# A change to a kernel

A Trainium2 kernel in raw Bass. Each change is traced through the code before it is run; then its result is given, and at the end why.

## The inputs

From the reference program:

~~~python
D_MODEL = 1024
BATCH = 1
SEQ = 512
DEPTH = 1
CHUNK = 64
PLE_DIM = 256
SG_BLOCK = 128
SG_GROUPS = 4
SG_WIDTH = 512
SG_GROUP_CH = SG_WIDTH // SG_GROUPS
SB_HEADS = 8
SB_HEAD_DIM = 64
SB_WIDTH = SB_HEADS * SB_HEAD_DIM
SB_QBLOCK = 128
IN_SIZES = (SG_WIDTH, SG_WIDTH, SB_WIDTH, SB_WIDTH, SB_WIDTH, D_MODEL, D_MODEL)
IN_PROJ_WIDTH = 2 * SG_WIDTH + 3 * SB_WIDTH + 2 * D_MODEL
IN_SPLITS = (SG_WIDTH, 2 * SG_WIDTH, 2 * SG_WIDTH + SB_WIDTH, 2 * SG_WIDTH + 2 * SB_WIDTH,
             2 * SG_WIDTH + 3 * SB_WIDTH, 2 * SG_WIDTH + 3 * SB_WIDTH + D_MODEL)
N_EXPERTS = 64
N_GROUPS = 8
TOPK_GROUPS = 4
TOP_K = 8
EXPERT_FF = 256
SHARED_FF = 256
ROUTED_SCALE = 2.5
MOE_BLOCK = 128
LN_EPS = 1e-5
DEEPNORM_ALPHA = (2.0 * DEPTH) ** 0.25
DEEPNORM_BETA = (8.0 * DEPTH) ** -0.25
kernel_name = "hybrid_sgmlp_stickbreak_moe_deepnorm"
_drawn_inputs = setup_inputs
def setup_inputs(seed: int = 0) -> dict:
    key = jax.random.key(seed)
    ks = jax.random.split(key, 26)
    L = DEPTH
    D = D_MODEL
    def nrm(k, shape, scale):
        return jax.random.normal(k, shape, jnp.float32) * scale
    return {
        "x": nrm(ks[0], (BATCH, SEQ, D), 1.0),
        "p": nrm(ks[1], (DEPTH, BATCH, SEQ, PLE_DIM), 1.0),
        "ln_in_g": 1.0 + nrm(ks[2], (D,), 0.02),
        "ln_in_b": nrm(ks[3], (D,), 0.02),
        "w_in": nrm(ks[4], (L, D, IN_PROJ_WIDTH), D ** -0.5),
        "sg_ln_g": 1.0 + nrm(ks[5], (L, SG_WIDTH), 0.02),
        "sg_ln_b": nrm(ks[6], (L, SG_WIDTH), 0.02),
        "sg_w_s": nrm(ks[7], (L, SG_GROUPS, SG_BLOCK, SG_BLOCK), SG_BLOCK ** -0.5),
        "sg_b_s": 1.0 + nrm(ks[8], (L, SG_GROUPS, SG_BLOCK), 0.1),
        "w_branch_a": nrm(ks[9], (L, SG_WIDTH, D), SG_WIDTH ** -0.5),
        "w_branch_b": nrm(ks[10], (L, SB_WIDTH, D), SB_WIDTH ** -0.5),
        "w_out": nrm(ks[11], (L, D, D), D ** -0.5 * DEEPNORM_BETA),
        "ln1_g": 1.0 + nrm(ks[12], (L, D), 0.02),
        "ln1_b": nrm(ks[13], (L, D), 0.02),
        "router_w": nrm(ks[14], (L, D, N_EXPERTS), D ** -0.5),
        "router_bias": nrm(ks[15], (L, N_EXPERTS), 0.01),
        "moe_w_gate": nrm(ks[16], (L, N_EXPERTS, D, EXPERT_FF), D ** -0.5),
        "moe_w_up": nrm(ks[17], (L, N_EXPERTS, D, EXPERT_FF), D ** -0.5),
        "moe_w_down": nrm(ks[18], (L, N_EXPERTS, EXPERT_FF, D), EXPERT_FF ** -0.5 * DEEPNORM_BETA),
        "sh_w_gate": nrm(ks[19], (L, D, SHARED_FF), D ** -0.5),
        "sh_w_up": nrm(ks[20], (L, D, SHARED_FF), D ** -0.5),
        "sh_w_down": nrm(ks[21], (L, SHARED_FF, D), SHARED_FF ** -0.5 * DEEPNORM_BETA),
        "ple_w_proj": nrm(ks[22], (L, PLE_DIM, D), PLE_DIM ** -0.5 * DEEPNORM_BETA),
        "ple_w_gate": nrm(ks[23], (L, D, D), D ** -0.5),
        "ln2_g": 1.0 + nrm(ks[24], (L, D), 0.02),
        "ln2_b": nrm(ks[25], (L, D), 0.02),
    }
def setup_inputs(seed=0):
    import zlib
    import numpy as np
    out = dict(_drawn_inputs(seed))
    spreads = {}
    factors = {'sg_ln_g': 3.49, 'sg_ln_b': 3.434, 'ln2_g': 2.854, 'ln2_b': 2.807}
    for name, (base, spread) in spreads.items():
        noise = np.random.default_rng([zlib.crc32(name.encode()), seed]).standard_normal(out[name].shape)
        drawn = base * np.exp(spread * noise) if base else spread * noise
        out[name] = __import__('jax').numpy.asarray(drawn.astype(out[name].dtype))
    for name, factor in factors.items():
        out[name] = (out[name] * factor).astype(out[name].dtype)
    return out
~~~

## The kernel

This version passes the check below. Parts that the changes do not touch are left out, as marked.

~~~python
from contextlib import ExitStack
from dataclasses import dataclass
import concourse.bass as bass
from concourse import mybir
P = 128
D = 1024
SEQ = 512
NT = SEQ // P
KD = D // P
SG = 512
SGG = 4
HEADS = 8
HD = 64
# ... lines 14 to 44 left out
class Memory:
    def __init__(self, nc, base, cap):
        def at(name, shape, dtype, kib):
            return nc.alloc_sbuf_tensor_at(name, shape, dtype, offset=base + int(kib * KB))
# ... lines 49 to 52 left out
        self.act_lo = at("act_lo", [P, KD, SEQ], F32R, 96)
        self.shift_row = at("shift_row", [1, D], F32, 112)
        self.one_row = at("one_row", [1, P], F32, 120)
        self.qT = at("qT", [P, 4, SEQ], F32, 112)
        self.kT = at("kT", [P, 4, SEQ], F32, 120)
        self.ybT_hi = at("ybT_hi", [P, 4, SEQ], F32R, 112)
        self.ybT_lo = at("ybT_lo", [P, 4, SEQ], F32R, 168)
        self.vsb = at("vsb", [P, NT, 512], F32, 128)
        self.merged = at("merged", [P, KD, SEQ], F32, 136)
        self.merged_hi = at("merged_hi", [P, KD, SEQ], F32R, 120)
        self.merged_lo = at("merged_lo", [P, KD, SEQ], F32R, 136)
        self.uT = at("uT", [P, SGG, SEQ], F32, 136)
        self.v = at("v_rows", [P, NT, SG], F32, 144)
        self.yaT_hi = at("yaT_hi", [P, 4, SEQ], F32R, 152)
        self.yaT_lo = at("yaT_lo", [P, 4, SEQ], F32R, 160)
        self.x = at("x_rows", [P, NT, D], F32, 152)
        self.ln_g = at("ln_g", [P, D], F32, 168)
        self.ln_b = at("ln_b", [P, D], F32, 172)
# ... lines 71 to 77 stand in the diff
        self.sg_w = at("sg_w", [P, SGG, P], F32, 189)
        self.sg_g = at("sg_g", [P, SG], F32, 176)
        self.sg_bb = at("sg_bb", [P, SG], F32, 178)
        self.ident = at("ident", [P, P], F32, 201)
# ... lines 82 to 86 left out
        self.slots = at("slots", [P, SEQ + P], F32, 202.75)
        self.slots_odd = at("slots_odd", [P, SEQ], F16, 206.5)
# ... lines 89 to 140 left out
def set_constants(nc, m, pool, base_set, constants_set, cap):
    nc.gpsimd.memset(m.ones_bf[:], 1.0).then_inc(base_set, 1)
    nc.gpsimd.memset(m.one_row[:], 1.0).then_inc(base_set, 1)
    nc.gpsimd.memset(m.ident[:], 0.0).then_inc(base_set, 1)
# ... lines 145 to 175 left out
class NormSemaphores:
    def __init__(self, nc, ctx):
        def sem(name):
            return ctx.enter_context(nc.semaphore(f"norm_{name}"))
# ... lines 180 to 187 left out
class RowNorm:
    SPREAD = 5
    def __init__(self, nc, m, ps, s, banks=(0,)):
        self.nc, self.m, self.ps, self.s, self.banks = nc, m, ps, s, banks
        self.before = s.norms * NT
# ... lines 193 to 217 left out
    def chained(self, dve, ins):
        self.s.links += 1
        ins.then_inc(self.s.chain, 1)
        dve.wait_ge(self.s.chain, self.s.links)
# ... lines 222 to 233 left out
    def finish(self, dve, t):
        dve.wait_ge(self.s.rooted, self.before + t + 1)
        scale_and_shift(self.nc, self.m, lambda ins: self.chained(dve, ins), t).then_inc(self.s.stats_done, 1)
    def centre(self, act, t):
        m = self.m
        act.wait_ge(self.s.stats_done, self.before + t + 1)
        self.nc.scalar.activation(m.x[:, t], m.x[:, t], ACT.Identity, bias=m.nmr[:, t],
                                  scale=m.rstd[:, t]).then_inc(self.s.scaled, 1)
    def gain(self, dve, t):
# ... lines 243 to 246 left out
        self.nc.vector.tensor_tensor(m.x[:, t], m.x[:, t], m.ln_g[:], ALU.mult).then_inc(self.s.gained, 1)
# ... lines 248 to 253 left out
    def finish_on_vector(self, dve, t, spread=False):
# ... lines 255 to 258 left out
        nc.vector.scalar_tensor_tensor(out=m.x[:, t], in0=m.x[:, t], scalar=m.mv[:, t, 0:1], in1=m.ln_g[:],
                                       op0=ALU.subtract, op1=ALU.mult).then_inc(s.scaled, 1)
# ... lines 261 to 271 left out
        nc.vector.scalar_tensor_tensor(out=m.x[:, t], in0=m.x[:, t], scalar=m.rstd[:, t], in1=shift,
                                       op0=ALU.mult, op1=ALU.add).then_inc(s.normed, 1)
# ... lines 274 to 276 left out
    def turn(self, pe, t):
        b = self.banks[t % len(self.banks)]
        pe.wait_ge(self.s.normed, self.before + t + 1)
        if t >= len(self.banks):
            pe.wait_ge(self.s.lo_done, self.before + t + 1 - len(self.banks))
        for k in range(KD):
            last = self.nc.tensor.transpose(self.ps[:, b + k // 4, (k % 4) * P:(k % 4 + 1) * P],
                                            self.m.x[:, t, k::KD], self.m.ident[:])
        last.then_inc(self.s.turned, 1)
    def high_part(self, act, t):
        act.wait_ge(self.s.turned, self.before + t + 1)
        self.nc.scalar.activation(self.m.act_hi[:, :, t * P:(t + 1) * P], self.view(t),
                                  ACT.Copy).then_inc(self.s.hi_done, 1)
# ... lines 290 to 295 left out
def dense_pieces(a):
    def columns(w, k, c, half, order="(p k) n -> p k n"):
        rows = k // 2
        return w.rearrange(order, p=P)[:, half * rows:(half + 1) * rows, c * 512:(c + 1) * 512]
    w_in, w_a, w_b, w_out = a["w_in"][0], a["w_branch_a"][0], a["w_branch_b"][0], a["w_out"][0]
    pieces = []
# ... lines 302 to 309 left out
    for half in range(2):
# ... lines 311 to 313 left out
class WeightRing:
    def __init__(self, nc, m, ctx, tag, pieces, raw):
        self.nc, self.m, self.pieces, self.raw = nc, m, pieces, raw
        self.slots = len(raw)
        self.loaded = [ctx.enter_context(nc.semaphore(f"{tag}_loaded{i}")) for i in range(self.slots)]
        self.hi_split = ctx.enter_context(nc.semaphore(f"{tag}_hi_split"))
        self.lo_split = ctx.enter_context(nc.semaphore(f"{tag}_lo_split"))
        self.half_loaded, self.half_hi, self.half_lo = (ctx.enter_context(nc.semaphore(f"{tag}_half_{kind}"))
                                                        for kind in ("loaded", "hi", "lo"))
        self.freed = {}
    def load(self, sp, i):
        if i >= self.slots:
            sp.wait_ge(self.lo_split, i - self.slots + 1)
        dst = self.raw[i % self.slots].rearrange("p (k n) -> p k n", n=512)
        src = self.pieces[i]
        if not isinstance(src, tuple):
            sp.dma_start(dst, src).then_inc(self.loaded[i % self.slots], 16)
        else:
            sp.dma_start(dst[:, :, 0:FF], src[0]).then_inc(self.loaded[i % self.slots], 16)
            sp.dma_start(dst[:, :, FF:512], src[1]).then_inc(self.loaded[i % self.slots], 16)
    def loads_of(self, i):
        return 16 * sum(1 + isinstance(self.pieces[j], tuple) for j in range(i % self.slots, i + 1, self.slots))
    def split_hi(self, act, i):
        act.wait_ge(self.loaded[i % self.slots], self.loads_of(i))
        if i >= NSPLIT:
# ... lines 339 to 349 stand in the diff
        self.nc.scalar.activation(self.m.w_hi[:, 0, cols], self.raw[0][:, cols],
                                  ACT.Copy).then_inc(self.hi_split if half else self.half_hi, 1)
    def split_lo_half(self, dve, half):
        cols = slice(half * HC // 2, (half + 1) * HC // 2)
# ... lines 354 to 356 left out
    def split_lo(self, eng, i, unit=None):
        eng.wait_ge(self.hi_split, i + 1)
        (unit or self.nc.vector).tensor_tensor(self.m.w_lo[:, i % NSPLIT], self.raw[i % self.slots],
                                     self.m.w_hi[:, i % NSPLIT].bitcast(F32),
                                     ALU.subtract).then_inc(self.lo_split, 1)
# ... lines 362 to 371 left out
class Expert:
    def __init__(self, r, quad, q):
        quad, q = quad + q // 4, q % 4
        self.r, self.quad, self.q = r, quad, q
        self.e = 4 * quad + q
        self.b = q % 2
        self.it = r * NE + self.e
        self.turn4 = r * (NE // 4) + quad + 1
        self.turn2 = r * (NE // 2) + 2 * quad + q // 2 + 1
        self.down_turn = r * (NE // 2 - 1) + 2 * quad + q // 2 + 1
    def next(self, n):
        return Expert(self.r, self.quad, self.q + n)
class FirstExperts:
    def __init__(self, nc, m, ctx, a, acc_odd_dram):
        def sem(name):
            return ctx.enter_context(nc.semaphore(f"moe_{name}"))
# ... lines 388 to 392 left out
    def load_half(self, sp, x, half):
        rows = self.weights[half][bass.ds(x.e, 1)].rearrange("o (p k) n -> p o (k n)", p=P)
        sp.dma_start(self.m.gu_raw[:, 2 * x.b + half:2 * x.b + half + 1], rows).then_inc(self.gu_in[x.b][half], 16)
# ... lines 396 to 404 left out
class MergedParts:
    def __init__(self, nc, m, ctx):
        self.nc, self.m = nc, m
        self.hi_done, self.lo_done, self.rows_in = (
            ctx.enter_context(nc.semaphore(f"merged_{n}")) for n in ("hi_done", "lo_done", "rows_in"))
    def high_part(self, act, c, merged, count):
        act.wait_ge(merged, count)
        self.nc.scalar.activation(self.m.merged_hi[:, c], self.m.merged[:, c], ACT.Copy).then_inc(self.hi_done, 1)
# ... lines 413 to 417 left out
def mix_stage(nc, m, ps, stack, norm_semaphores, a, h0, ring, merged_parts, CAP):
    MAIN, SIDE, Z, TURN, YB = (0, 1), 2, (3, 4), (5, 6), 7
    SGT = 3
    FIRST_UNITS = (0, 1, 2, 7)
    NPAIRS = NT * HEADS // 2
    def sem(name):
        return stack.enter_context(nc.semaphore(f"mix_{name}"))
    half_used, projected, gelu_out, copied = sem("half_used"), sem("projected"), sem("gelu_out"), sem("copied")
# ... lines 426 to 431 left out
    z_ready, neg_ready, sig_ready, a_ready = sem("z_ready"), sem("neg_ready"), sem("sig_ready"), sem("a_ready")
    neg_masked, pos_masked = sem("neg_masked"), sem("pos_masked")
    a_turned, aT_ready, av_done = sem("a_turned"), sem("aT_ready"), sem("av_done")
    yb_hi, yb_lo = sem("yb_hi"), sem("yb_lo")
    gate_sum, branch_sum, gate_ready, merged = sem("gate_sum"), sem("branch_sum"), sem("gate_ready"), sem("merged")
    chain, base_set, constants_set = sem("chain"), sem("base_set"), sem("constants_set")
    norm = RowNorm(nc, m, ps, norm_semaphores, banks=(3, 5))
    for c in range(5):
        ring.freed[2 * c], ring.freed[2 * c + 1] = (half_used, c + 1), (projected, 4 * c + 4)
# ... lines 441 to 454 stand in the diff
        def load_rows(t):
# ... lines 456 to 463 stand in the diff
        sp.dma_start(m.sg_w[:], a["sg_w_s"][0].rearrange("g i j -> i g j")).then_inc(small_in, 16)
        norm.store(sp, 0, h0)
# ... lines 466 to 480 left out
    def gpsimd(pool):
# ... lines 482 to 485 left out
        for s in range(NT * HEADS):
            n = width(s)
            pool.wait_ge(neg_ready, s + 1)
            keep_past(m.sig_neg[:, s % 2, n - P:n], 1.0).then_inc(neg_masked, 1)
            pool.wait_ge(sig_ready, s + 1)
            keep_past(m.sig_pos[s % 4][:, n - P:n], 0.0).then_inc(pos_masked, 1)
    def tensor(pe):
        def unit_start(u):
# ... lines 494 to 497 left out
            elif u - 2 >= 8:
                pe.wait_ge(copied, u - 2 - 8 + 1)
# ... lines 500 to 517 left out
        def first_unit(between):
            for i in range(2):
                w_hi, w_lo = ring.hi(i), ring.lo(i)
                rows = [(m.act_hi[:, 4 * i + k, 0:P], m.act_lo[:, 4 * i + k, 0:P]) for k in range(4)]
# ... lines 522 to 594 left out
        def gate_part(g, part):
            j, f = divmod(g, 4)
            cols = slice(f * P, (f + 1) * P)
            bank = MAIN[g % 2]
            i = 10 + 3 * j + part // 2
            if part == 0:
                if g < 2:
                    pe.wait_ge(copied, 12 - 1 + g)
                else:
                    pe.wait_ge(gate_ready, g - 1)
            if f == 0 and part % 2 == 0:
                ring.ready(pe, i)
            for k in (2 * (part % 2), 2 * (part % 2) + 1):
                kk = 4 * (part // 2) + k
                last = product3(nc, ps[:, bank], ring.hi(i)[:, k, cols], ring.lo(i)[:, k, cols],
                                m.act_hi[:, kk], m.act_lo[:, kk], kk == 0, kk == KD - 1)
            if part == 1 and f == 3:
                last.then_inc(half_used, 1)
            if part < 3:
                return
            last.then_inc(gate_sum, 1)
            i += 1
            if f == 0:
                ring.ready(pe, i)
            if g >= 1:
                pe.wait_ge(merged, g)
            else:
                pe.wait_ge(ya_lo, NT)
            y_hi, y_lo = (m.yaT_hi, m.yaT_lo) if j < 2 else (m.ybT_hi, m.ybT_lo)
            if g == 8:
                pe.wait_ge(yb_lo, NT)
            for k in range(4):
                last = product3(nc, ps[:, SIDE], ring.hi(i)[:, k, cols], ring.lo(i)[:, k, cols],
                                y_hi[:, k], y_lo[:, k], k == 0, k == 3)
# ... lines 629 to 650 stand in the diff
            pe.wait_ge(aT_ready, 2 * p + 2)
            if j == 0 and qb:
                pe.wait_ge(yb_lo, qb)
            for c in range(qb + 1):
# ... lines 655 to 675 stand in the diff
                gate_part(g, part)
    def turned_view(bank):
        return ps[:, bank].rearrange("p (k n) -> p k n", n=P)
    def scalar(act):
# ... lines 680 to 688 left out
        ring.split_hi(act, 1)
        norm.high_part(act, 1)
        norm.deviate(act, 2)
        ring.split_hi(act, 2)
# ... lines 693 to 704 left out
        for t in range(NT):
            act.wait_ge(v_stats, t + 1)
            v = m.v[:, t]
            nc.scalar.activation(v, v, ACT.Identity, bias=m.nmr[:, t], scale=m.rstd[:, t]).then_inc(v_scaled, 1)
        ring.split_hi(act, 4)
        ring.split_hi(act, 5)
        for f in range(4):
            gelu(4 + f, m.uT[:, f])
            if f >= 2:
                ring.split_hi(act, 4 + f)
        def high_ya(t):
            act.wait_ge(ya_ready, t + 1)
            nc.scalar.activation(m.yaT_hi[:, :, t * P:(t + 1) * P], m.uT[:, :, t * P:(t + 1) * P],
                                 ACT.Copy).then_inc(ya_hi, 1)
        ring.split_hi(act, 8)
        ring.split_hi(act, 9)
        high_ya(0)
        high_ya(1)
        ring.split_hi(act, 10)
        high_ya(2)
        high_ya(3)
        ring.split_hi(act, 11)
        nc.scalar.activation(m.peak[:], m.eps[:], ACT.Sigmoid)
        ring.split_hi(act, 12)
        def gate(g):
            act.wait_ge(gate_sum, g + 1)
            if g >= 2:
                act.wait_ge(merged, g - 1)
            nc.scalar.activation(m.gate[:, g % 2], ps[:, MAIN[g % 2]], ACT.Sigmoid).then_inc(gate_ready, 1)
# ... lines 734 to 766 stand in the diff
                ring.split_hi(act, i)
            merged_parts.high_part(act, g - 8, merged, g + 1)
    def vector(dve):
        done = [0]
        def chained(ins):
            done[0] += 1
            ins.then_inc(chain, 1)
            dve.wait_ge(chain, done[0])
        def rows_statistics(t):
            dve.wait_ge(norm_semaphores.rows_in[t], 16)
            norm.statistics(dve, t)
# ... lines 778 to 786 stand in the diff
        rows_statistics(2)
        norm.finish_on_vector(dve, 2)
        rows_statistics(3)
# ... lines 790 to 792 left out
        ring.split_lo(dve, 2)
        ring.split_lo(dve, 3)
        for t in range(NT):
            dve.wait_ge(gelu_out, t + 1)
            chained(nc.vector.bn_stats(m.stats[:, t, 0], m.v[:, t]))
            nc.vector.bn_aggr(m.mv[:, t], m.stats[:, t, 0:1]).then_inc(v_moments, 1)
        for t in range(NT):
            dve.wait_ge(v_rooted, t + 1)
            scale_and_shift(nc, m, chained, t).then_inc(v_stats, 1)
        dve.wait_ge(sg_turned, 1)
        chained(nc.vector.tensor_copy(m.sg_wT[:], ps[:, SGT].rearrange("p (g n) -> p g n", n=P)))
        nc.vector.memset(m.sg_wT[HD:P, :, 0:HD], 0.0).then_inc(sg_w_ready, 1)
# ... lines 805 to 811 left out
        def copy_out(u, dst):
            dve.wait_ge(projected, u + 1)
            nc.vector.tensor_copy(dst, ps[:, MAIN[u % 2]]).then_inc(copied, 1)
        def gate_u(t):
# ... lines 816 to 819 left out
            nc.vector.tensor_tensor(y, y, mixed.rearrange("p (g i) -> p g i", i=P), ALU.mult).then_inc(ya_ready, 1)
# ... lines 821 to 835 left out
        copy_out(14, m.kT[:, 2])
        low_ya(0)
        low_ya(1)
        ring.split_lo(dve, 10)
        copy_out(15, m.kT[:, 3])
        low_ya(2)
        low_ya(3)
        ring.split_lo(dve, 11)
        for t in range(NT):
            copy_out(16 + t, m.vsb[:, t])
        ring.split_lo(dve, 12)
        for b in range(2):
            last = nc.vector.memset(m.stick[:, b, P:SEQ + 1:P], 1.0)
        chained(last)
        def merge(g):
            j, f = divmod(g, 4)
            rows = m.merged[:, 4 * (j % 2) + f]
            dve.wait_ge(gate_ready, g + 1)
            dve.wait_ge(branch_sum, g + 1)
            gate = m.gate[:, g % 2]
            if j < 2:
                nc.vector.tensor_tensor(rows, gate, ps[:, SIDE], ALU.mult).then_inc(merged, 1)
            else:
                chained(nc.vector.tensor_tensor(gate, gate, ps[:, SIDE], ALU.mult))
                nc.vector.tensor_tensor(rows, rows, gate, ALU.add).then_inc(merged, 1)
        def low_yb(qb):
            dve.wait_ge(yb_hi, qb + 1)
# ... lines 863 to 886 stand in the diff
                ring.split_lo(dve, i)
            merged_parts.low_part(dve, g - 8)
    return Stage(sync, tensor, scalar, vector, gpsimd)
def out_stage(nc, m, ps, stack, norm_semaphores, a, h0, h1, ring, merged_parts, routing, early):
    MAIN = (7, 2)
    FIRST = DENSE_PIECES - 4
    def sem(name):
        return stack.enter_context(nc.semaphore(f"out_{name}"))
    summed, added = sem("summed"), sem("added")
    for half in range(2):
        ring.freed[FIRST + half], ring.freed[FIRST + 2 + half] = (summed, 2 * NT - 1), (summed, 2 * NT)
    norm = RowNorm(nc, m, ps, norm_semaphores, banks=(0, 3))
    routing.rows_stored = (norm_semaphores.rows_out, 16 * (norm.before + NT))
    routing.row_norm, routing.products_done = norm, (summed, 2 * NT)
# ... lines 901 to 949 left out
    def vector(dve):
        ring.split_lo(dve, FIRST + 3)
        dve.wait_ge(merged_parts.rows_in, 16 * NT)
        for t in range(NT):
            for c in range(2):
# ... lines 955 to 962 left out
                last = nc.vector.scalar_tensor_tensor(out=row, in0=row, scalar=ALPHA, in1=ps[:, MAIN[u % 2]],
                                                      op0=ALU.mult, op1=ALU.add).then_inc(added, 1)
# ... lines 965 to 981 left out
        early.store_zeros(pool)
        early.clear(pool, 1)
# ... lines 984 to 990 stand in the diff
    def __init__(self, nc, m, ps, ctx, a, ring, acc_dram, acc_odd_dram):
        def sem(name):
            return ctx.enter_context(nc.semaphore(f"route_{name}"))
        self.nc, self.m, self.ps, self.a, self.ring = nc, m, ps, a, ring
        self.acc, self.acc_odd = acc_dram, acc_odd_dram
        self.router_in, self.down_in = sem("router_in"), sem("down_in")
        self.router_hi, self.router_split, self.logits, self.logits_out, self.logits_turned, self.scored = (
            sem("router_hi"), sem("router_split"), sem("logits"), sem("logits_out"), sem("logits_turned"), sem("scored"))
        self.picked, self.counted, self.peak_ready = sem("picked"), sem("counted"), sem("peak_ready")
        self.weighed = sem("weighed")
        self.gu_sum, self.silu_out, self.h_ready = sem("gu_sum"), sem("silu_out"), sem("h_ready")
        self.turned, self.hT_ready, self.summed, self.acc_ready = (sem("turned"), sem("hT_ready"), sem("summed"),
# ... lines 1003 to 1021 left out
        nc, m, ps = self.nc, self.m, self.ps
# ... lines 1023 to 1027 left out
    def turn_scores(self, pe):
        nc, m, ps = self.nc, self.m, self.ps
        pe.wait_ge(self.logits_out, 1)
# ... lines 1031 to 1034 left out
    def gate_up(self, pe, t, begin=0, end=KD):
        nc, m, ps, ring = self.nc, self.m, self.ps, self.ring
        for kk in range(begin, end):
# ... lines 1038 to 1040 left out
            last = product3(nc, ps[:, self.MAIN[t]], m.act_hi[:, kk, t * P:(t + 1) * P],
# ... lines 1042 to 1045 left out
    def count(self, pe):
        nc, m, ps = self.nc, self.m, self.ps
# ... lines 1048 to 1052 left out
        for o in range(NT):
            last = nc.tensor.matmul(ps[:, self.POS, self.ALL], m.ones_bf[:], m.pick_bf[:, o],
                                    start=(o == 0), stop=(o == NT - 1))
# ... lines 1056 to 1066 stand in the diff
    def down(self, pe, t):
        nc, m, ps = self.nc, self.m, self.ps
        if t == 0:
            pe.wait_ge(self.down_in, 16)
        pe.wait_ge(self.hT_ready, t + 1)
        if t >= 2:
# ... lines 1073 to 1078 stand in the diff
                                        m.sh_down[:, j * D + c * 512:j * D + (c + 1) * 512],
                                        start=(j == 0), stop=(j == 1))
        last.then_inc(self.summed, 1)
# ... lines 1082 to 1086 left out
    def split_router_high(self, act):
        act.wait_ge(self.router_in, 32)
        self.nc.scalar.activation(self.m.r_hi[:], self.m.router[:], ACT.Copy).then_inc(self.router_hi, 1)
    def sigmoid(self, act):
        act.wait_ge(self.logits_turned, 1)
        self.nc.scalar.activation(self.m.score[:],
                                  self.ps[:, self.SCORE, 0:NT * NE].rearrange("p (t e) -> p t e", e=NE),
                                  ACT.Sigmoid).then_inc(self.scored, 1)
# ... lines 1095 to 1098 left out
    def copy_hT(self, act, t):
        act.wait_ge(self.turned, t + 1)
        self.nc.scalar.activation(self.m.sh_hT[:, :, t * P:(t + 1) * P],
                                  self.ps[:, self.TURN[t % 2], 0:2 * P].rearrange("p (j n) -> p j n", n=P),
                                  ACT.Copy).then_inc(self.hT_ready, 1)
    def chained(self, dve, ins):
        self.links += 1
        ins.then_inc(self.chain, 1)
        dve.wait_ge(self.chain, self.links)
# ... lines 1108 to 1112 left out
    def copy_logits(self, dve):
        nc, m = self.nc, self.m
        dve.wait_ge(self.logits, 1)
        nc.vector.tensor_copy(m.logit[0:NE, :], self.ps[0:NE, self.LOGIT]).then_inc(self.logits_out, 1)
    def pick(self, dve):
        nc, m = self.nc, self.m
        def chained(ins):
            self.chained(dve, ins)
# ... lines 1121 to 1154 left out
    def weigh(self, dve):
        nc, m = self.nc, self.m
        def chained(ins):
            self.chained(dve, ins)
# ... lines 1159 to 1166 left out
        for part in range(3):
# ... lines 1168 to 1173 left out
        nc, m, ps = self.nc, self.m, self.ps
# ... lines 1175 to 1185 left out
    def add_rows(self, dve, t):
        m, b = self.m, self.SUM[t]
        dve.wait_ge(self.summed, t + 1)
        rows = m.x[:, t].rearrange("p (c n) -> p c n", n=512)
        self.nc.vector.scalar_tensor_tensor(out=rows, in0=rows, scalar=ALPHA, in1=self.ps[:, b:b + 2],
                                            op0=ALU.mult, op1=ALU.add).then_inc(self.acc_ready, 1)
def experts_stage(nc, m, ps, stack, a, h1, acc_dram, acc_odd_dram, CAP, early, routing, embedding):
# ... lines 1193 to 1200 left out
    def sem(name):
        return stack.enter_context(nc.semaphore(f"moe_{name}"))
# ... lines 1203 to 1211 left out
    gu_sum, silu_out, h_ready = sem("gu_sum"), sem("silu_out"), sem("h_ready")
# ... lines 1213 to 1245 left out
    def sync(sp):
# ... lines 1247 to 1258 left out
        def body(r, first):
# ... lines 1260 to 1263 left out
            def step(x, at=99):
# ... lines 1265 to 1289 left out
    def tensor(pe):
# ... lines 1291 to 1311 left out
        def gate_up(x, half):
            if half == 0:
                pe.wait_ge(gu_lo, 2 * x.it + 2 + 2 * LEAD)
                pe.wait_ge(x_lo, x.it + 1 + LEAD)
                pe.wait_ge(h_ready, x.it - 1 + LEAD)
# ... lines 1317 to 1326 left out
        def turn_h(x):
            pe.wait_ge(h_ready, x.it + 1 + LEAD)
# ... lines 1329 to 1333 left out
        def down(x, bank=Y, halves=(0, 1)):
# ... lines 1335 to 1338 left out
            for c in halves:
                for j in range(2):
                    rows, cols = slice(j * CAP, (j + 1) * CAP), slice(j * D + c * 512, j * D + (c + 1) * 512)
# ... lines 1342 to 1345 left out
        def body(r, first):
# ... lines 1347 to 1351 left out
            def step(x, at=99):
# ... lines 1353 to 1383 left out
            all_experts(pe, r, step)
# ... lines 1385 to 1396 left out
        routing.turn_h(pe, 0)
        routing.turn_h(pe, 1)
# ... lines 1399 to 1405 stand in the diff
            locate_part(Expert(0, 0, q), WEIGHT_COLS + 8 * q, 3, located)
        routing.down(pe, 1)
        rounds(pe, body, embedding.tensor, late=True)
    def scalar(act):
        def split(x, half):
# ... lines 1411 to 1413 left out
            nc.scalar.activation(m.w_hi[:, 2 * x.b + half], m.gu_raw[:, 2 * x.b + half],
                                 ACT.Copy).then_inc(gu_hi, 1)
        def split_down(x, at=99):
# ... lines 1417 to 1421 left out
            nc.scalar.activation(m.dn_hi[:, x.b], down_raw(x, at), ACT.Copy).then_inc(dn_hi, 1)
        def split_x(x):
            act.wait_ge(x_turned, x.it + 1 + LEAD4)
            nc.scalar.activation(m.xgT_hi[:, x.b].rearrange("p (c n) -> p c n", c=2), x_banks(),
                                 ACT.Copy).then_inc(x_hi, 1)
# ... lines 1427 to 1429 left out
        def split_hT(x):
            act.wait_ge(h_turned, x.it + 1)
            nc.scalar.activation(m.hT_hi[:, x.b], ps[:, HT, 0:2 * CAP], ACT.Copy).then_inc(hT_hi, 1)
# ... lines 1433 to 1438 left out
        def put_list(x, at=99):
# ... lines 1440 to 1445 left out
        def scale_y(x, bank=Y):
            act.wait_ge(y_sum, x.it + 1 + LEAD)
            act.wait_ge(put[x.b], 16 * (x.turn2 - 1 + ZEROS[x.b]))
            nc.scalar.activation(m.y[x.b][0:CAP].rearrange("p (c n) -> p c n", n=512), ps[0:CAP, bank:bank + 2],
                                 ACT.Copy,
                                 scale=m.found[0:CAP, bass.ds(x.e, 1), 1:2].rearrange("p o c -> p (o c)")) \
              .then_inc(y_ready, 1)
        def body(r, first):
# ... lines 1454 to 1458 left out
            def step(x, at=99):
# ... lines 1460 to 1511 left out
    def vector(dve):
# ... lines 1513 to 1546 left out
        def split_down(x, at=99):
# ... lines 1548 to 1550 left out
        def split_x(x):
            dve.wait_ge(x_hi, x.it + 1)
            nc.vector.tensor_tensor(m.xgT_lo[:, x.b].rearrange("p (c n) -> p c n", c=2), x_banks(),
                                    m.xgT_hi[:, x.b].bitcast(F32).rearrange("p (c n) -> p c n", c=2),
                                    ALU.subtract).then_inc(x_lo, 1)
        def times_up(x):
            dve.wait_ge(silu_out, x.it + 1)
            nc.vector.tensor_tensor(m.h[0:CAP, x.b], m.silu[0:CAP, x.b], ps[0:CAP, GU[x.b], FF:2 * FF],
                                    ALU.mult).then_inc(h_ready, 1)
# ... lines 1560 to 1563 left out
        def body(r, first):
# ... lines 1565 to 1574 left out
            def step(x, at=99):
# ... lines 1576 to 1604 left out
        dve.sem_inc(h_ready, LEAD)
# ... lines 1606 to 1619 left out
        one_hot(Expert(0, 0, 1))
        find_rows()
        routing.times_up(dve, 3)
# ... lines 1623 to 1631 stand in the diff
        find(Expert(0, 0, 2))
        list_rows(Expert(0, 0, 2))
        find(Expert(0, 0, 3), SECOND_COLS)
# ... lines 1635 to 1638 left out
    def gpsimd(pool):
        last_token = pool.to_reg(SEQ - 1)
# ... lines 1641 to 1658 left out
        def body(r, first):
# ... lines 1660 to 1662 left out
            def step(x, at=99):
# ... lines 1664 to 1683 left out
class Embedding:
    MAIN, TURN, PT = (0, 1), (3, 5), (7, 0)
    def __init__(self, nc, m, ps, ctx, norm_semaphores, a, acc_dram, acc_odd_dram, out):
        def sem(name):
            return ctx.enter_context(nc.semaphore(f"ple_{name}"))
        self.nc, self.m, self.ps, self.a, self.norm_semaphores = nc, m, ps, a, norm_semaphores
        self.acc, self.out = (acc_dram, acc_odd_dram), out
        w = a["ple_w_gate"][0].rearrange("(p k) n -> p k n", p=P)
        self.ring = WeightRing(nc, m, ctx, "ple", [w[:, 4 * half:4 * half + 4, c * 512:(c + 1) * 512]
                                                   for c in range(2) for half in range(2)], m.ple_raw)
# ... lines 1694 to 1698 left out
        self.summed, self.gate_ready, self.gate_used, self.added = (sem("summed"), sem("gate_ready"),
                                                                    sem("gate_used"), sem("added"))
    def begin(self):
# ... lines 1702 to 1743 left out
    def tensor(self, pe):
        nc, m, ps, ring, MAIN = self.nc, self.m, self.ps, self.ring, self.MAIN
        def turn(t):
            pe.wait_ge(self.row_sum, t + 1)
            if t >= 2:
                pe.wait_ge(self.lo_done, t - 1)
            b = self.TURN[t % 2]
            for k in range(KD):
                last = nc.tensor.transpose(ps[:, b + k // 4, (k % 4) * P:(k % 4 + 1) * P], m.x[:, t, k::KD], m.ident[:])
            last.then_inc(self.turned, 1)
# ... lines 1754 to 1803 left out
        nc, m, ps, ring = self.nc, self.m, self.ps, self.ring
# ... lines 1805 to 1839 left out
        nc, m, ps, ring = self.nc, self.m, self.ps, self.ring
# ... lines 1841 to 1889 left out
        ps = ctx.enter_context(nc.psum_tensor("ps", [P, 8, 512], F32))
        norm = NormSemaphores(nc, ctx)
        ring = WeightRing(nc, m, ctx, "dense", dense_pieces(a), [m.raw[:, i] for i in range(NRAW)])
        merged_parts = MergedParts(nc, m, ctx)
        early = FirstExperts(nc, m, ctx, a, acc_odd_dram)
        routing = Routing(nc, m, ps, ctx, a, ring, acc_dram, acc_odd_dram)
# ... lines 1896 to 1944 left out
~~~

## The check

Each version is built for the chip and then run in the instruction-level simulator with its race detector on. The run must end, and the outputs must be finite and agree with the reference within bounds. A version can fail by a data race, a semaphore race, a deadlock, NaN or inf, wrong values, a read of memory that it has not written, or a refusal by the build. The simulator fills memory that was never written with NaN and refuses most reads of bytes that still belong to an earlier tile.

## Change 1, to the kernel above

~~~diff
--- before.py
+++ after.py
@@ -71,7 +71,7 @@
         self.sig_neg = at("sig_neg", [P, 2, 512], F32, 176)
         self.sig_pos = [at(f"sig_pos{i}", [P, 512], F32, kib) for i, kib in enumerate((180, 182, 197, 199))]
         self.stick = at("stick", [P, 2, 520], F32, 184)
-        self.aT = at("aT", [P, 2, 512], F32, 189)
+        self.aT = [at(f"aT{i}", [P, 2, 512], F32, kib) for i, kib in enumerate((189, 172))]
         self.gate = at("gate", [P, 2, 512], F32, 193)
         self.sg_wT = at("sg_wT", [P, SGG, P], F32, 197)
         self.sg_b = at("sg_b", [P, SGG * P], F32, 199)
@@ -339,11 +339,10 @@
             act.wait_ge(*self.freed[i - NSPLIT])
         self.nc.scalar.activation(self.m.w_hi[:, i % NSPLIT], self.raw[i % self.slots],
                                   ACT.Copy).then_inc(self.hi_split, 1)
-    def load_halves(self, sp):
+    def load_half(self, sp, half):
         dst = self.raw[0].rearrange("p (k n) -> p k n", n=512)
-        for half in range(2):
-            sp.dma_start(dst[:, 2 * half:2 * half + 2], self.pieces[0][:, 2 * half:2 * half + 2]) \
-              .then_inc(self.loaded[0] if half else self.half_loaded, 16)
+        sp.dma_start(dst[:, 2 * half:2 * half + 2], self.pieces[0][:, 2 * half:2 * half + 2]) \
+          .then_inc(self.loaded[0] if half else self.half_loaded, 16)
     def split_hi_half(self, act, half):
         cols = slice(half * HC // 2, (half + 1) * HC // 2)
         act.wait_ge(self.loaded[0] if half else self.half_loaded, 16)
@@ -441,14 +440,25 @@
     for j in range(4):
         ring.freed[10 + 3 * j] = (half_used, 5 + j + 1)
         ring.freed[11 + 3 * j], ring.freed[12 + 3 * j] = (gate_sum, 4 * j + 4), (branch_sum, 4 * j + 4)
-    SPLIT_AFTER_PAIR = {1: (13,), 6: (14,), 7: (15,), 8: (16,), 14: (17,), 15: (18, 19)}
+    SPLIT_IN_STEP = {0: (13,), 3: (14, 15), 4: (16,), 7: (17,)}
     SPLIT_AFTER_GATE = {10: (20,), 11: (21,), 12: (22,), 14: (23,), 15: (24,)}
     LAST_BEFORE_H0 = DENSE_PIECES - 6
     def width(s):
         return (s // HEADS + 1) * P
-    def block_done(p):
-        qb, last = divmod(p - 3, 4)
-        return qb if p >= 3 and last == 3 else None
+    NARROW = 2 * HEADS
+    NARROW_PAIRS = NARROW // 2
+    def columns(s):
+        begin = SEQ // 2 * (s // 2 % 2) if s < NARROW else 0
+        return slice(begin, begin + width(s))
+    STEPS = NPAIRS // 2
+    def z_bank(s):
+        return (Z if s < NARROW or s // 2 % 2 == 0 else TURN)[s % 2]
+    def turn_bank(s):
+        return (TURN if s < NARROW or s // 2 % 2 else Z)[s % 2]
+    def turned_buffer(s):
+        return m.aT[0 if s < NARROW else s // 2 % 2][:, s % 2, columns(s)]
+    def block_done(step):
+        return step // 2 - 1 if step >= 3 and step % 2 else None
     def unit_bank(u):
         return FIRST_UNITS[u] if u < len(FIRST_UNITS) else MAIN[u % 2]
     def sync(sp):
@@ -456,8 +466,9 @@
             sp.dma_start(m.x[:, t], a["x"][0][t * P:(t + 1) * P, :]).then_inc(norm_semaphores.rows_in[t], 16)
         load_rows(0)
         norm.load_gain(sp, a["ln_in_g"])
-        ring.load_halves(sp)
+        ring.load_half(sp, 0)
         load_rows(1)
+        ring.load_half(sp, 1)
         ring.load(sp, 1)
         load_rows(2)
         load_rows(3)
@@ -629,22 +640,30 @@
             last.then_inc(branch_sum, 1)
         def scores(p):
             qb, j = divmod(p, HEADS // 2)
-            n = width(2 * p)
-            if p:
+            if p == 0:
+                pe.wait_ge(copied, 8)
+            elif p % 2 == 0:
                 pe.wait_ge(sig_ready, 2 * p)
-            else:
-                pe.wait_ge(copied, 8)
+            if p > NARROW_PAIRS:
+                pe.wait_ge(aT_ready, 2 * p - 2)
             for e in range(2):
                 rows = slice(HD * e, HD * e + HD)
-                nc.tensor.matmul(ps[:, Z[e], 0:n], m.qT[rows, j, qb * P:(qb + 1) * P],
-                                 m.kT[rows, j, 0:n], start=True, stop=True).then_inc(z_ready, 1)
+                last = nc.tensor.matmul(ps[:, z_bank(2 * p + e), columns(2 * p)], m.qT[rows, j, qb * P:(qb + 1) * P],
+                                        m.kT[rows, j, 0:width(2 * p)], start=True, stop=True)
+                if p >= NARROW_PAIRS:
+                    last.then_inc(z_ready, 1)
+                elif p % 2 == 1:
+                    last.then_inc(z_ready, 2)
         def turn(s):
             pe.wait_ge(a_ready, s + 1)
-            if s >= 2:
-                pe.wait_ge(aT_ready, s - 1)
-            for c in range(width(s) // P):
-                last = nc.tensor.transpose(ps[:, TURN[s % 2], c * P:(c + 1) * P],
-                                           m.sig_pos[s % 4][:, c * P:(c + 1) * P], m.ident[:])
+            if s < NARROW and s >= 4 and s % 4 == 0:
+                pe.wait_ge(aT_ready, s)
+            if s >= NARROW:
+                pe.wait_ge(sig_ready, s + 1)
+            begin = columns(s).start
+            for c in range(0, width(s), P):
+                last = nc.tensor.transpose(ps[:, turn_bank(s), begin + c:begin + c + P],
+                                           m.sig_pos[s % 4][:, c:c + P], m.ident[:])
             last.then_inc(a_turned, 1)
         def weighted_values(p):
             qb, j = divmod(p, HEADS // 2)
@@ -655,21 +674,25 @@
                 for e in range(2):
                     h = 2 * j + e
                     last = nc.tensor.matmul(ps[HD * e:HD * e + HD, YB, j * P:(j + 1) * P],
-                                            m.vsb[:, c, h * HD:(h + 1) * HD], m.aT[:, e, c * P:(c + 1) * P],
+                                            m.vsb[:, c, h * HD:(h + 1) * HD],
+                                            turned_buffer(h + HEADS * qb)[:, c * P:(c + 1) * P],
                                             start=(c == 0), stop=(c == qb))
             last.then_inc(av_done, 1)
-        for p in range(NPAIRS + 1):
-            if p < NPAIRS:
-                scores(p)
-            for part in (2 * p, 2 * p + 1):
-                gate_part(part // 4, part % 4)
-            if p >= 2:
-                weighted_values(p - 2)
-            if p >= 1:
-                turn(2 * p - 2)
-                turn(2 * p - 1)
+        for step in range(STEPS):
+            scores(2 * step)
+            scores(2 * step + 1)
+            for part in range(4):
+                gate_part(step, part)
+            if step >= 1:
+                weighted_values(2 * step - 2)
+                weighted_values(2 * step - 1)
+            for s in range(4 * step, 4 * step + 4):
+                turn(s)
+        gate_part(8, 0)
+        gate_part(8, 1)
+        weighted_values(NPAIRS - 2)
+        weighted_values(NPAIRS - 1)
         gate_part(8, 2)
-        weighted_values(NPAIRS - 1)
         gate_part(8, 3)
         for g in range(9, 16):
             for part in range(4):
@@ -734,33 +757,42 @@
         def high_yb(qb):
             act.wait_ge(av_done, 4 * qb + 4)
             nc.scalar.activation(m.ybT_hi[:, :, qb * P:(qb + 1) * P], turned_view(YB), ACT.Copy).then_inc(yb_hi, 1)
-        for p in range(NPAIRS + 1):
-            if block_done(p) is not None:
-                high_yb(block_done(p))
-            if p < NPAIRS:
-                for s in (2 * p, 2 * p + 1):
-                    n = width(s)
-                    act.wait_ge(z_ready, s + 1)
-                    if s >= 2:
-                        act.wait_ge(a_ready, s - 1)
-                    if s >= 4:
-                        act.wait_ge(a_turned, s - 3)
-                    nc.scalar.activation(m.sig_neg[:, s % 2, 0:n], ps[:, Z[s % 2], 0:n], ACT.Sigmoid,
-                                         scale=-HD ** -0.5).then_inc(neg_ready, 1)
-                    nc.scalar.activation(m.sig_pos[s % 4][:, 0:n], ps[:, Z[s % 2], 0:n], ACT.Sigmoid,
-                                         scale=HD ** -0.5).then_inc(sig_ready, 1)
-            if p >= 1:
-                for r in (2 * p - 2, 2 * p - 1):
-                    act.wait_ge(a_turned, r + 1)
-                    if r >= 2:
-                        act.wait_ge(av_done, r // 2)
-                    nc.scalar.activation(m.aT[:, r % 2, 0:width(r)], ps[:, TURN[r % 2], 0:width(r)],
-                                         ACT.Copy).then_inc(aT_ready, 1)
-            if p % 2 == 0 and p >= 2:
-                gate(p // 2 - 1)
-            for i in SPLIT_AFTER_PAIR.get(p, ()):
+        def sigmoids(s):
+            if s < NARROW:
+                act.wait_ge(z_ready, s // 4 * 4 + 4)
+            else:
+                act.wait_ge(z_ready, s + 1)
+            if s >= 2:
+                act.wait_ge(a_ready, s - 1)
+            if s >= 4:
+                act.wait_ge(a_turned, s - 3)
+            n = width(s)
+            z = ps[:, z_bank(s), columns(s)]
+            nc.scalar.activation(m.sig_neg[:, s % 2, 0:n], z, ACT.Sigmoid,
+                                 scale=-HD ** -0.5).then_inc(neg_ready, 1)
+            nc.scalar.activation(m.sig_pos[s % 4][:, 0:n], z, ACT.Sigmoid, scale=HD ** -0.5).then_inc(sig_ready, 1)
+        def copy_turned(r):
+            act.wait_ge(a_turned, r // 4 * 4 + 4 if r < NARROW else r + 1)
+            if r >= 4:
+                act.wait_ge(av_done, 2 * (r // 4))
+            nc.scalar.activation(turned_buffer(r), ps[:, turn_bank(r), columns(r)], ACT.Copy).then_inc(aT_ready, 1)
+        for step in range(STEPS):
+            if step:
+                gate(step - 1)
+                for r in range(4 * step - 4, 4 * step):
+                    copy_turned(r)
+            if block_done(step) is not None:
+                high_yb(block_done(step))
+            for s in range(4 * step, 4 * step + 4):
+                sigmoids(s)
+            for i in SPLIT_IN_STEP.get(step, ()):
                 ring.split_hi(act, i)
+        gate(STEPS - 1)
+        for r in range(2 * NPAIRS - 4, 2 * NPAIRS):
+            copy_turned(r)
+        ring.split_hi(act, 18)
         high_yb(NT - 1)
+        ring.split_hi(act, 19)
         for g in range(8, 16):
             gate(g)
             for i in SPLIT_AFTER_GATE.get(g, ()):
@@ -778,9 +810,9 @@
         rows_statistics(0)
         norm.finish_on_vector(dve, 0, spread=True)
         ring.split_lo_half(dve, 0)
+        rows_statistics(1)
         norm.low_part(dve, 0)
         ring.split_lo_half(dve, 1)
-        rows_statistics(1)
         norm.finish_on_vector(dve, 1)
         ring.split_lo(dve, 1)
         norm.low_part(dve, 1)
@@ -863,24 +895,27 @@
             nc.vector.tensor_tensor(m.ybT_lo[:, :, qb * P:(qb + 1) * P], turned_view(YB),
                                     m.ybT_hi[:, :, qb * P:(qb + 1) * P].bitcast(F32),
                                     ALU.subtract).then_inc(yb_lo, 1)
-        for p in range(NPAIRS + 1):
-            if block_done(p) is not None:
-                low_yb(block_done(p))
-            if p < NPAIRS:
-                for s in (2 * p, 2 * p + 1):
-                    n = width(s)
-                    b = s % 2
-                    dve.wait_ge(neg_masked, s + 1)
-                    chained(nc.vector.tensor_tensor_scan(m.stick[:, b, 0:n][:, ::-1], m.sig_neg[:, b, 0:n][:, ::-1],
-                                                         m.sig_neg[:, b, 0:n][:, ::-1], 1.0, ALU.mult, ALU.bypass))
-                    dve.wait_ge(pos_masked, s + 1)
-                    nc.vector.tensor_tensor(m.sig_pos[s % 4][:, 0:n], m.sig_pos[s % 4][:, 0:n],
-                                            m.stick[:, b, 1:n + 1], ALU.mult).then_inc(a_ready, 1)
-            if p % 2 == 0 and p >= 2:
-                merge(p // 2 - 1)
-            for i in SPLIT_AFTER_PAIR.get(p, ()):
+        for step in range(STEPS):
+            if step:
+                merge(step - 1)
+            if block_done(step) is not None:
+                low_yb(block_done(step))
+            for s in range(4 * step, 4 * step + 4):
+                n = width(s)
+                b = s % 2
+                dve.wait_ge(neg_masked, s + 1)
+                sig_neg = m.sig_neg[:, b, 0:n][:, ::-1]
+                chained(nc.vector.tensor_tensor_scan(m.stick[:, b, 0:n][:, ::-1], sig_neg, sig_neg, 1.0,
+                                                     ALU.mult, ALU.bypass))
+                dve.wait_ge(pos_masked, s + 1)
+                pos = m.sig_pos[s % 4][:, 0:n]
+                nc.vector.tensor_tensor(pos, pos, m.stick[:, b, 1:n + 1], ALU.mult).then_inc(a_ready, 1)
+            for i in SPLIT_IN_STEP.get(step, ()):
                 ring.split_lo(dve, i)
+        merge(STEPS - 1)
+        ring.split_lo(dve, 18)
         low_yb(NT - 1)
+        ring.split_lo(dve, 19)
         for g in range(8, 16):
             merge(g)
             for i in SPLIT_AFTER_GATE.get(g, ()):
@@ -984,7 +1019,7 @@
     return Stage(sync, tensor, scalar, vector, gpsimd)
 class Routing:
     LOGIT, SCORE, MAIN, POS = 7, 3, (5, 6, 1, 2), 7
-    TURN, SUM = (4, 0), (5, 1, 5, 5)
+    TURN, SUM = (1, 0), (5, 1, 5, 5)
     ADDED = (0, 0, 1, 3)
     ALL = slice(NT * NE, (NT + 1) * NE)
     GU_PIECE = DENSE_PIECES
@@ -1056,11 +1091,9 @@
         last.then_inc(self.counted, 1)
     def turn_h(self, pe, t):
         nc, m, ps = self.nc, self.m, self.ps
-        pe.wait_ge(self.h_ready, t + 1)
+        pe.wait_ge(self.h_ready, max(t, self.MAIN.index(self.TURN[0])) + 1)
         if t >= 2:
             pe.wait_ge(self.hT_ready, t - 1)
-        elif self.TURN[t] == self.LOGIT:
-            pe.wait_ge(self.logits_out, 1)
         for j in range(2):
             last = nc.tensor.transpose(ps[:, self.TURN[t % 2], j * P:(j + 1) * P], m.sh_h[:, t, j::2], m.ident[:])
         last.then_inc(self.turned, 1)
@@ -1073,6 +1106,8 @@
             pe.wait_ge(self.acc_ready, self.ADDED[t])
         else:
             pe.wait_ge(self.h_ready, 2 * t + 2)
+        if t == 1:
+            pe.wait_ge(self.hT_ready, NT)
         for c in range(2):
             for j in range(2):
                 last = nc.tensor.matmul(ps[:, self.SUM[t] + c], m.sh_hT[:, j, t * P:(t + 1) * P],
@@ -1399,7 +1434,6 @@
         routing.down(pe, 0)
         routing.turn_h(pe, 2)
         routing.turn_h(pe, 3)
-        pe.wait_ge(routing.hT_ready, NT)
         turn_x(Expert(0, 0, 0))
         pe.wait_ge(routing.weighed, 1)
         for q in range(2):
@@ -1623,9 +1657,9 @@
         routing.weigh(dve)
         routing.add_rows(dve, 0)
         find_weights()
+        split_x(Expert(0, 0, 0))
         one_hot(Expert(0, 0, 2))
         one_hot(Expert(0, 0, 3))
-        split_x(Expert(0, 0, 0))
         routing.add_rows(dve, 1)
         split(Expert(0, 0, 1), 0)
         dve.wait_ge(located, 4 + LEAD)
~~~

### Trace

1. The hunks, in diff order.
 - `Memory.aT` becomes two [P, 2, 512] F32 buffers, at 189 and 172 KiB.
 - `load_halves` becomes `load_half(sp, half)`.
 - In `mix_stage`, `SPLIT_IN_STEP`, `columns`, `z_bank`, `turn_bank` and `turned_buffer` are new, and `block_done` now goes by step. Banks Z = (3, 4) and TURN = (5, 6) swap roles for s >= 16.
 - `sync` places row load 1 between the two halves of piece 0.
 - `scores`, `turn`, `weighted_values` and the tensor loop now run in 8 steps of two pairs (z_ready, sig_ready, aT_ready, a_turned, av_done).
 - The scalar loop gains `sigmoids` and `copy_turned`.
 - Vector: `rows_statistics(1)` moves up, and the stick loop is stepped.
 - Routing: TURN = (1, 0), a larger h_ready wait, and the hT_ready wait moved into `down(1)`.
 - `split_x(Expert(0, 0, 0))` moves ahead of two `one_hot` calls.

2. Space for aT. Each buffer holds 2*512*4 = 4096 bytes. aT[0] keeps 189 to 193. aT[1] covers 172 to 176. Printed residents there are `ln_b` at 172 (4 KiB) and `ybT_lo = at("ybT_lo", [P, 4, SEQ], F32R, 168)`, which is 4*512*4 = 8 KiB, 168 to 176. So aT[1][:, 0] occupies the bytes of ybT_lo[:, 2], and aT[1][:, 1] those of ybT_lo[:, 3], column for column. Question: are the two live together? Step 6 answers after the schedule is known.

3. Piece 0 halves. Half 0 signals half_loaded and half 1 signals loaded[0], each 16, as before. Only issue order on the sync queue changes, and `split_hi_half` waits on each separately. Closed. `rows_statistics(1)` still waits for rows_in[1] and works on tile 1.

4. Scores and banks.
 - Narrow pairs: p=0 and p=1 write columns 0:128 and 256:384 of banks 3 and 4. Each odd pair adds 2+2 to z_ready, so step 0 ends at 4, which `s // 4 * 4 + 4` demands. p=2 waits sig_ready 4, after all four sigmoids.
 - Narrow turns: `s % 4 == 0` waits aT_ready s, so the previous four copies have left banks 5 and 6. ACT waits for all four turns before reading. No bank meets two engines.
 - Wide: p=8 uses banks 3, 4 and waits sig_ready 16. p=9 uses banks 5, 6 and waits aT_ready 16, covering copies 0..15. turn(16) returns into bank 3 after sig_ready 17, so its scores are consumed. p=10 waits sig_ready 20 and aT_ready 18, so copies 16, 17 have left Z. p=15, the last, waits aT_ready 28, after copies 26 and 27 from TURN. Closed.

5. Can the loops stall?
 - Step 0: PE scores; ACT sigmoids 0..3; DVE a_ready 4; PE turns. Splitting 13 needs freed[13 - NSPLIT], and NSPLIT is in left-out lines.
 - Step 5: PE scores(11) wants aT_ready 20. ACT at step 5 runs gate(4) on gate_sum 5 from PE step 4, then copies 16..19 on a_turned up to 20 and av_done 8, both from PE step 4. gate_part(5, 3) wants merged 5, from DVE merge(4) at its step 5.
 - wv(8) wants yb_lo 2: `block_done(5)` = 1, high_yb(1) wants av_done 8, present from PE step 4.
 - Tail: copies 28..31 need turns of step 7 and av_done 14; wv(14) and wv(15) follow, then high_yb(3) at av_done 16 and yb_lo 4, needed by gate_part(8, 3). Piece 18 is split before that and piece 17 in step 7. No cycle appears in the printed waits.

6. Lifetimes of aT[1] and ybT_lo. `turned_buffer` picks aT[1] for s = 18, 19, 22, 23, 26, 27, 30, 31. DVE writes `m.ybT_lo[:, :, qb * P:(qb + 1) * P]` at step 3 (qb=0), step 5 (qb=1), step 7 (qb=2) and the tail (qb=3).
 - ACT step 5 copies r=18 and 19, width 384, into aT[1][:, e, 0:384]. That overwrites ybT_lo[:, 2:4, 0:128], written at step 3 and not read until gate group 8 (`if g == 8: pe.wait_ge(yb_lo, NT)`). The block-0 low parts of k = 2, 3 are lost.
 - Next, ACT runs high_yb(1), and DVE low_yb(1) writes ybT_lo[:, 2:4, 128:256], which is aT[1][:, e, 128:256]. wv(8) waits yb_lo 2, so wv(9), later on PE, reads aT[1] for c=1 after it has been replaced by low parts.
 - Finally r=30, 31 have width 512 and overwrite every column of k = 2, 3. low_yb(3) restores only columns 384:512.

7. Is this collision an unordered access instead? Copy 18 follows a_turned 19, hence a_ready 19, which DVE raises after low_yb(0). low_yb(1) follows yb_hi 2, raised by ACT after copies 18, 19. wv(9) follows yb_lo 2. Copies 22 and 23 follow av_done 10, hence wv(9). At step 7, copies 26 and 27 precede high_yb(2), low_yb(2) gives yb_lo 3, and wv(12) waits for it before wv(13) reads. low_yb(3) follows av_done 16. The Trainium skill states that VectorE and ScalarE queues are strict FIFO and that an engine-attached increment fires on completion, so the chain orders every conflicting pair. The detector has no unordered pair here; the bytes are simply wrong.

8. Size of the error. For s=18, 128 of 384 key weights are replaced by low parts, which are rounding residues of a float32r split, so query block 2 of heads 2 and 3 loses a middle key block. In gate groups 8 to 15, stick-breaking weights between 0 and 1 stand where residues belong, for 384 tokens and two of four k slices. They multiply w_branch_b and pass through the gate into `merged`, and on into routing. All numbers remain finite.

9. Routing. TURN[0] = 1 is MAIN[2], and `max(t, 2) + 1` = 3 makes turn_h(0) wait until times_up(2) has read bank 1. down(1) sums into banks 1 and 2 and now waits hT_ready 4, after every copy from bank 1; its branch shown waits h_ready 4 for t=1 or acc_ready. turn_x's bank lies in left-out lines. split_x has its x_hi wait with it, and x_turned comes from turn_x before `routing.weighed`, so moving it earlier adds no dependency on the one_hot calls behind it.

10. The overlap at 172 KiB is certain on every schedule, ordered by existing semaphores and finite, while the new bank, semaphore and step waits hold on the printed lines. The run should finish and disagree with the reference: wrong values are forecast.

Verdict before the run: it gives wrong values (chance of passing: 4 in 100).

### Result

The version read memory that it had not written, or went out of bounds.

~~~text
RuntimeError: Attempt to read data for sbuf tensor aT1_78 (id: 35) accessed memory that's potentially conflicting with
  - ybT_lo_59 (line 48, 
~~~

## Trying a fix

Steps 2 and 6 found it: the message's aT1_78 is the second aT buffer at 172 KiB, and ybT_lo_59 the tensor covering it; the message is cut afterwards. The repair must supply storage dead between copy and product: the already turned sig_pos[2] and sig_pos[3].

~~~diff
--- before.py
+++ after.py
@@ -72,5 +72,5 @@
         self.sig_pos = [at(f"sig_pos{i}", [P, 512], F32, kib) for i, kib in enumerate((180, 182, 197, 199))]
         self.stick = at("stick", [P, 2, 520], F32, 184)
-        self.aT = [at(f"aT{i}", [P, 2, 512], F32, kib) for i, kib in enumerate((189, 172))]
+        self.aT = at("aT", [P, 2, 512], F32, 189)
         self.gate = at("gate", [P, 2, 512], F32, 193)
         self.sg_wT = at("sg_wT", [P, SGG, P], F32, 197)
@@ -457,5 +457,7 @@
         return (TURN if s < NARROW or s // 2 % 2 else Z)[s % 2]
     def turned_buffer(s):
-        return m.aT[0 if s < NARROW else s // 2 % 2][:, s % 2, columns(s)]
+        if s < NARROW or s // 2 % 2 == 0:
+            return m.aT[:, s % 2, columns(s)]
+        return m.sig_pos[s % 4][:, columns(s)]
     def block_done(step):
         return step // 2 - 1 if step >= 3 and step % 2 else None
@@ -767,4 +769,6 @@
             if s >= 4:
                 act.wait_ge(a_turned, s - 3)
+            if s >= NARROW + 4 and s % 4 >= 2:
+                act.wait_ge(av_done, 2 * (s // 4))
             n = width(s)
             z = ps[:, z_bank(s), columns(s)]
~~~

Copy 18 follows a_turned 19, so sig_pos[2] is dead, and sigmoids(22) now waits av_done 10, after wv(9). PE reaches wv(9) without needing sigmoids 22 or 23, so no cycle appears. Space shrinks to the old total. The risk is the tail: wv(15) reads 197 to 201 KiB later than turn(31) did, and a left-out load may reuse those bytes. The printed lines weigh towards a pass. Chance of passing: 72 in 100.

The patched version passed the check.

The run confirms that the patched version ends with values within bounds; it was not run on a chip. The patch cures the fault and keeps two homes for the wide pairs. It gives up an overlap: `sigmoids` 22, 23, 26, 27, 30 and 31 now wait for the previous odd pair's product. "Space shrinks to the old total" is false: 172 to 176 KiB already lay inside `ybT_lo`, so no bytes were added or freed.

## Why change 1 failed

The rule is the check's: most reads through one name of bytes that another tensor wrote last are refused. Before the change, `aT` held only 189 to 193 KiB, apart from `ybT_lo`, so no order between the two was needed. The refused read is likely that of `weighted_values(9)` at c = 1.

A chip would be harmed: attention weights become rounding residues and low parts become weights. This follows from the code; not run.

The trace in hindsight. Step 6 found the buffers, the columns and the harmful order of writes and read. The error is step 10: "The run should finish and disagree with the reference". It assumed that a read ordered by semaphores and holding finite bytes is let through. Step 7 likewise stopped at "the bytes are simply wrong" and did not test the read against the check's own sentence, that the simulator refuses most reads of bytes that still belong to an earlier tile. That sentence stops the run, likely at `weighted_values(9)`, c = 1, whose last writer is `low_yb(1)` under the name `ybT_lo`.

The value error of step 8 was therefore never reached under the checker. Step 7's ordering holds on the printed lines. Step 1 also describes the banks wrongly, with "swap roles for s >= 16": by `z_bank` and `turn_bank` each wide pair puts its scores and its turned weights in the same banks, Z for even pairs and TURN for odd ones. Step 4 uses the banks rightly, so nothing in the forecast rests on it.

To carry over. When a buffer is added at a fixed SBUF offset over another tensor, find for each read which name last wrote those bytes. Under this check most reads through the other name are refused before any value is compared, even when semaphores order every access.
